# A change to a kernel

A Trainium2 kernel in Tile for eight cores. Each change is traced through the code before it is run; then its result is given, and at the end why.

## The inputs

From the reference program:

~~~python
D_MODEL = 1024
BATCH = 1
SEQ = 512
DEPTH = 2
POOL_WIDTH = D_MODEL // 4
FOURIER_WIDTH = D_MODEL // 4
ATTN_WIDTH = D_MODEL // 2
POOL_WINDOWS = (2, 4, 8, 16)
N_POOL_GROUPS = len(POOL_WINDOWS)
POOL_GROUP_DIM = POOL_WIDTH // N_POOL_GROUPS
N_FOURIER_GROUPS = 4
FOURIER_GROUP_DIM = FOURIER_WIDTH // N_FOURIER_GROUPS
ATTN_HEADS = 4
ATTN_HEAD_DIM = ATTN_WIDTH // (2 * ATTN_HEADS)
ATTN_V_DIM = 2 * ATTN_HEAD_DIM
Q_BLOCK = 128
D_FF = 2816
IN_COLS = POOL_WIDTH + FOURIER_WIDTH + 3 * ATTN_WIDTH
NORM_EPS = 1e-6
kernel_name = "hybrid_pool_fourier_diffattn_macaron_encoder"
_drawn_inputs = setup_float32
def setup_float32(seed: int = 0) -> dict:
    key = jax.random.key(0)
    ks = jax.random.split(key, 24)
    f32 = jnp.float32
    def nrm(k, shape, fan_in):
        return jax.random.normal(k, shape, f32) * (fan_in ** -0.5)
    def gain(k, shape):
        return 1.0 + 0.05 * jax.random.normal(k, shape, f32)
    return {
        "x": jax.random.normal(ks[0], (BATCH, SEQ, D_MODEL), f32),
        "ffn1_norm": gain(ks[1], (DEPTH, D_MODEL)),
        "ffn1_w_gate": nrm(ks[2], (DEPTH, D_MODEL, D_FF), D_MODEL),
        "ffn1_w_up": nrm(ks[3], (DEPTH, D_MODEL, D_FF), D_MODEL),
        "ffn1_w_down": nrm(ks[4], (DEPTH, D_FF, D_MODEL), D_FF),
        "mix_norm": gain(ks[5], (DEPTH, D_MODEL)),
        "w_in": nrm(ks[6], (DEPTH, D_MODEL, IN_COLS), D_MODEL),
        "pool_w": nrm(ks[7], (DEPTH, N_POOL_GROUPS, POOL_GROUP_DIM, POOL_GROUP_DIM), POOL_GROUP_DIM),
        "pool_scale": gain(ks[8], (DEPTH, POOL_WIDTH)),
        "fourier_w": nrm(ks[9], (DEPTH, FOURIER_WIDTH, FOURIER_WIDTH), FOURIER_WIDTH),
        "lam_q1": 0.1 * jax.random.normal(ks[10], (DEPTH, ATTN_HEAD_DIM), f32),
        "lam_k1": 0.1 * jax.random.normal(ks[11], (DEPTH, ATTN_HEAD_DIM), f32),
        "lam_q2": 0.1 * jax.random.normal(ks[12], (DEPTH, ATTN_HEAD_DIM), f32),
        "lam_k2": 0.1 * jax.random.normal(ks[13], (DEPTH, ATTN_HEAD_DIM), f32),
        "attn_head_norm": gain(ks[14], (DEPTH, ATTN_WIDTH)),
        "w_out": nrm(ks[15], (DEPTH, D_MODEL, D_MODEL), D_MODEL),
        "ffn2_norm": gain(ks[16], (DEPTH, D_MODEL)),
        "ffn2_w_gate": nrm(ks[17], (DEPTH, D_MODEL, D_FF), D_MODEL),
        "ffn2_w_up": nrm(ks[18], (DEPTH, D_MODEL, D_FF), D_MODEL),
        "ffn2_w_down": nrm(ks[19], (DEPTH, D_FF, D_MODEL), D_FF),
        "final_norm": gain(ks[20], (D_MODEL,)),
    }
def setup_float32(seed=0):
    import zlib
    import numpy as np
    out = dict(_drawn_inputs(seed))
    spreads = {}
    factors = {'lam_k1': 2.683}
    for name, (base, spread) in spreads.items():
        noise = np.random.default_rng([zlib.crc32(name.encode()), seed]).standard_normal(out[name].shape)
        drawn = base * np.exp(spread * noise) if base else spread * noise
        out[name] = __import__('jax').numpy.asarray(drawn.astype(out[name].dtype))
    for name, factor in factors.items():
        out[name] = (out[name] * factor).astype(out[name].dtype)
    return out
def setup_inputs():
    return {k: jnp.asarray(v).astype(jnp.bfloat16) for k, v in setup_float32(0).items()}
~~~

## The kernel

This version passes the check below.

~~~python
import math
import ml_dtypes
import numpy as np
import concourse.bass as bass
from concourse import mybir
F32 = mybir.dt.float32
BF = mybir.dt.bfloat16
I32 = mybir.dt.int32
AF = mybir.ActivationFunctionType
OP = mybir.AluOpType
ET = mybir.EngineType
GROUPS = [list(range(8))]
EPS = 1e-6
WINDOWS = (2, 4, 8, 16)
SLOPES = [2.0 ** (-8.0 * (i + 1) / 4) for i in range(4)]
def input_shard_spec():
    s = ("core_a", "core_b", "hbm")
    return {
        "ffn1_w_gate": (None, None, s),
        "ffn1_w_up": (None, None, s),
        "ffn1_w_down": (None, s, None),
        "ffn2_w_gate": (None, None, s),
        "ffn2_w_up": (None, None, s),
        "ffn2_w_down": (None, s, None),
    }
def _bf(a):
    return np.ascontiguousarray(a).astype(ml_dtypes.bfloat16)
def _tables():
    p = np.arange(128)
    eye = np.eye(128)
    ident = _bf(np.concatenate([eye, 0.5 * eye, np.ones((128, 128))], axis=1))
    s = np.arange(512)
    ang = 2 * np.pi * ((s[:, None] * s[None, :]) % 512) / 512
    cs = np.stack([np.cos(ang), -np.sin(ang)], 0) / math.sqrt(512)
    dft = _bf(cs.reshape(2, 4, 128, 512).transpose(2, 0, 1, 3).reshape(128, 4096))
    pool = np.zeros((4, 512, 512))
    for g, w in enumerate(WINDOWS):
        left = w // 2
        right = w - 1 - left
        for t in range(512):
            lo, hi = max(t - left, 0), min(t + right + 1, 512)
            pool[g, lo:hi, t] += 1.0 / (hi - lo)
            pool[g, t, t] -= 1.0
    band = np.zeros((4, 128, 4, 144))
    for k in range(4):
        c0, c1 = max(0, 128 * k - 8), min(512, 128 * k + 136)
        band[:, :, k, : c1 - c0] = pool[:, 128 * k : 128 * k + 128, c0:c1]
    pool = _bf(band.reshape(512, 576))
    c = np.arange(64)
    a2 = 2 * np.pi * ((c[:, None] * c[None, :]) % 64) / 64
    cc, sc = np.cos(a2) / 8.0, np.sin(a2) / 8.0
    csm = np.zeros((2, 64, 64))
    for b in range(2):
        csm[b, :, 0:32] = cc[:, 32 * b : 32 * b + 32]
        csm[b, :, 32:64] = sc[:, 32 * b : 32 * b + 32]
    csm = _bf(csm.reshape(128, 64))
    y = np.arange(1024) - 384
    win = -np.abs(p[:, None] - y[None, :]).astype(np.float32)
    bias = np.concatenate([win * sl for sl in SLOPES], axis=0).astype(np.float32)
    lam = np.zeros((2, 258), np.float32)
    for l in range(2):
        lam[l, l * 128 : (l + 1) * 128] = -1.0
        lam[l, 256] = 0.8 - 0.6 * math.exp(-0.3 * l)
        lam[l, 257] = 1.0
    return ident, dft, pool, csm, bias, lam
def kernel(tc, ins, outs):
    nc = tc.nc
    PE, ACT, DVE, SP = nc.tensor, nc.scalar, nc.vector, nc.sync
    t_id, t_dft, t_pool, t_csm, t_bias, t_lam = [
        nc.inline_tensor(a, name=n)
        for a, n in zip(_tables(), ("c_id", "c_dft", "c_pool", "c_csm", "c_bias", "c_lam"))
    ]
    rank = SP.partition_id()
    arank = ACT.partition_id()
    head, qh = rank // 2, rank % 2
    ahead, aqh = arank // 2, arank % 2
    import contextlib
    with contextlib.ExitStack() as st:
        cpool = st.enter_context(tc.sbuf_pool(name="const", bufs=1))
        wpool = st.enter_context(tc.sbuf_pool(name="work", bufs=2))
        psum = st.enter_context(tc.psum_pool(name="psum", bufs=1))
        st.enter_context(tc.manual_schedule(engines={ET.PE, ET.Activation, ET.DVE, ET.Pool, ET.SP}))
        def big(shape, dt=F32):
            return psum.tile(shape, dt, name="big", tag="big", bufs=4)
        def aux(shape, dt=F32):
            return psum.tile(shape, dt, name="aux", tag="aux", bufs=1)
        def ssum(shape, dt=F32):
            return psum.tile(shape, dt, name="ss", tag="ss", bufs=1)
        def gated(dma, on):
            if on is not None:
                tc.add_manual_dep(
                    dma.ins, on.ins.name,
                    mybir.DependencyInfo(mybir.DependencyClass.Sync, mybir.DependencyReason.DATA),
                    reason="pace",
                )
        x2 = ins["x"][0] if len(ins["x"].shape) == 3 else ins["x"]
        xo = cpool.tile([32, 2, 1024], BF, name="xo")
        ident = cpool.tile([128, 384], BF, name="ident")
        rows0 = cpool.tile([8, 128], BF, name="rows0")
        rows = cpool.tile([60, 128], BF, name="rows")
        dum = cpool.tile([1, 2], F32, name="dum")
        DVE.memset(dum[:], 0.0)
        def warm_table(func):
            ACT.activation(dum[:, 1:2], dum[:, 0:1], func)
        ACT.dma_start(out=ident[:], in_=t_id[:, :])
        SP.dma_start(out=xo[:, 0, :], in_=x2[bass.ds(rank * 32, 32), :])
        ACT.dma_start(out=rows0[:], in_=ins["ffn1_norm"][0].rearrange("(k p) -> k p", p=128))
        SP.dma_start(out=xo[:, 1, :], in_=x2[bass.ds(rank * 32 + 256, 32), :])
        nc.gpsimd.memset(rows[:], 0.0)
        warm_table(AF.Silu)
        I1 = ident[:, 0:128]
        I05 = ident[:, 128:256]
        ONES = ident[:, 256:384]
        def load_rows():
            for i, nm in enumerate(("ffn1_norm", "mix_norm", "ffn2_norm")):
                nc.gpsimd.dma_start(out=rows[i * 16 : i * 16 + 16, :], in_=ins[nm][:, :].rearrange("l (k p) -> (l k) p", p=128))
            nc.gpsimd.dma_start(out=rows[48:56, :], in_=ins["final_norm"][:].rearrange("(k p) -> k p", p=128))
        def load_rows2(on):
            gated(SP.dma_start(out=rows[56:58, :], in_=ins["attn_head_norm"][:, bass.ds(head * 128, 128)]), on)
            gated(SP.dma_start(out=rows[58:60, 0:64], in_=ins["pool_scale"][:, bass.ds(head * 64, 64)]), on)
        wg, wu, wd = {}, {}, {}
        def ffn_loads(l, f):
            wg[l, f] = cpool.tile([128, 8, 352], BF, name=f"wg{l}{f}", tag=f"wg{f}")
            wu[l, f] = cpool.tile([128, 8, 352], BF, name=f"wu{l}{f}", tag=f"wu{f}")
            wd[l, f] = cpool.tile([128, 3, 1024], BF, name=f"wd{l}{f}", tag=f"wd{f}")
            g = ins[f"ffn{f}_w_gate"][l].rearrange("(k p) c -> p k c", p=128)
            u = ins[f"ffn{f}_w_up"][l].rearrange("(k p) c -> p k c", p=128)
            d = ins[f"ffn{f}_w_down"][l]
            out = []
            for k in (0, 4):
                out.append(lambda on, k=k: gated(SP.dma_start(out=wg[l, f][:, k : k + 4, :], in_=g[:, k : k + 4, :]), on))
                out.append(lambda on, k=k: gated(SP.dma_start(out=wu[l, f][:, k : k + 4, :], in_=u[:, k : k + 4, :]), on))
            out.append(lambda on: gated(SP.dma_start(out=wd[l, f][:, 0:2, :], in_=d[0:256, :].rearrange("(k p) c -> p k c", p=128)), on))
            out.append(lambda on: gated(SP.dma_start(out=wd[l, f][0:96, 2, :], in_=d[256:352, :]), on))
            return out
        first = ffn_loads(0, 1)
        for fn in first[:2]:
            fn(None)
        win, woa, wop, wof, fw, pw = {}, {}, {}, {}, {}, {}
        def mix_alloc(l):
            win[l] = cpool.tile([128, 8, 448], BF, name=f"win{l}", tag="win")
            woa[l] = cpool.tile([128, 1024], BF, name=f"woa{l}", tag="woa")
            wop[l] = cpool.tile([64, 1024], BF, name=f"wop{l}", tag="wop")
            wof[l] = cpool.tile([128, 2, 1024], BF, name=f"wof{l}", tag="wof")
            fw[l] = cpool.tile([64, 256], BF, name=f"fw{l}", tag="fw")
            pw[l] = cpool.tile([32, 64], BF, name=f"pw{l}", tag="pw")
        def mix_loads(l):
            mix_alloc(l)
            W = ins["w_in"][l].rearrange("(k p) c -> p k c", p=128)
            WO = ins["w_out"][l]
            out = []
            for o, base, n, mul in ((128, 1024, 128, head), (0, 512, 128, head), (256, 1536, 128, head)):
                out.append(lambda on, o=o, base=base, n=n, mul=mul: gated(
                    SP.dma_start(out=win[l][:, :, o : o + n], in_=W[:, :, bass.ds(mul * n + base, n)]), on))
            def small(on):
                gated(SP.dma_start(out=win[l][:, :, 384:416], in_=W[:, :, bass.ds(rank * 32, 32)]), on)
                gated(SP.dma_start(out=win[l][:, :, 416:448], in_=W[:, :, bass.ds(rank * 32 + 256, 32)]), on)
            out.append(small)
            def wo(on):
                gated(SP.dma_start(out=fw[l][:], in_=ins["fourier_w"][l][bass.ds(head * 64, 64), :]), on)
                gated(SP.dma_start(out=pw[l][:], in_=ins["pool_w"][l].rearrange("g c d -> (g c) d")[bass.ds(rank * 32, 32), :]), on)
                gated(SP.dma_start(out=wof[l][:], in_=WO[256:512, :].rearrange("(k p) c -> p k c", p=128)), on)
            out.append(wo)
            def wo2(on):
                gated(SP.dma_start(out=wop[l][:], in_=WO[bass.ds(head * 64, 64), :]), on)
                gated(SP.dma_start(out=woa[l][:], in_=WO[bass.ds(head * 128 + 512, 128), :]), on)
            out.append(wo2)
            return out
        dft = cpool.tile([128, 2, 4, 512], BF, name="dft")
        pmat = cpool.tile([128, 4, 144], BF, name="pmat")
        csm = cpool.tile([64, 64], BF, name="csm")
        bias = cpool.tile([128, 2, 512], F32, name="bias")
        def ld_small(on):
            gated(SP.dma_start(out=csm[:], in_=t_csm[bass.ds(qh * 64, 64), :]), on)
        def ld_bias(on):
            for h in range(2):
                gated(SP.dma_start(out=bias[:, h, :], in_=t_bias[bass.ds(head * 128, 128), bass.ds((384 - 256 * h) - qh * 128, 512)]), on)
        def ld_dft(on, i):
            gated(SP.dma_start(out=dft[:, i], in_=t_dft[:, i * 2048 : (i + 1) * 2048].rearrange("p (k t) -> p k t", k=4)), on)
        def ld_pool(on):
            gated(SP.dma_start(out=pmat[:], in_=t_pool[bass.ds(head * 128, 128), :].rearrange("p (k t) -> p k t", k=4)), on)
        res = [psum.tile([128, 8, 32], F32, name=f"res{h}", bufs=1) for h in range(2)]
        gcol0 = cpool.tile([128, 8], F32, name="gcol0")
        for h in range(2):
            if h == 1:
                tp0 = ssum([128, 8], BF)
                PE.transpose(tp0[:], rows0[:], I1[0:8, 0:8])
                DVE.tensor_copy(gcol0[:], tp0[:])
            for d in range(8):
                PE.matmul(res[h][:, d, :], xo[:, h, d * 128 : (d + 1) * 128], I1[0:32, 0:32],
                          start=(d == 0), stop=(d == 7), skip_group_check=True)
        gcol = cpool.tile([128, 60], F32, name="gcol")
        def gains():
            tp = aux([128, 60], BF)
            PE.transpose(tp[:], rows[:], I1[0:60, 0:60])
            DVE.tensor_copy(gcol[:], tp[:])
            DVE.tensor_scalar(out=gcol[:, 48:56], in0=tp[:, 48:56], scalar1=0.375, scalar2=None, op0=OP.mult)
        hT = [cpool.tile([128, 8, 8, 32], BF, name=f"hT{h}") for h in range(2)]
        recv = [cpool.tile([128, 8, 256], BF, name=f"recv{h}") for h in range(2)]
        send = [cpool.tile([128, 8, 8, 32], BF, name=f"send{h}") for h in range(2)]
        class Block:
            def __init__(self, outs_):
                self.outs = outs_
                self.cm = tc.collective(replica_groups=GROUPS, shared_outs=outs_, sems=len(outs_))
                self.cc = self.cm.__enter__()
                self.left = len(outs_)
            def fire(self, i, in_ap, **kw):
                sem = self.cc.sems[i]
                inc = self.cc.remote_dma_broadcast_einops(self.outs[i], in_ap, remote_sem=sem, **kw)
                self.cc.wait_inc(sem, inc, acquire=[self.outs[i]])
                self.left -= 1
                if self.left == 0:
                    self.cm.__exit__(None, None, None)
        def keep_warm(n, dst=None):
            t = big([128, 512]) if dst is None else dst
            for _ in range(n):
                PE.matmul(t[:, 0:256], ONES, ident[:, 0:256], start=True, stop=True, skip_group_check=True)
        def flat(t):
            return t.rearrange("p a b c -> p a (b c)")
        def flat4(t):
            return t.rearrange("p a b c -> p (a b c)")
        hTq = [flat4(hT[h][:]).rearrange("p (q r k i) -> p q r k i", q=2, r=8, k=8) for h in range(2)]
        sendq = [[flat4(send[h][:])[:, q * 1024 : (q + 1) * 1024].rearrange("p (s d i) -> p s d i", s=8, d=8) for q in range(2)] for h in range(2)]
        recvq = [[recv[h][:].rearrange("p a b -> p (a b)")[:, q * 1024 : (q + 1) * 1024].rearrange("p (r f) -> p r f", r=8) for q in range(2)] for h in range(2)]
        A2A = dict(rearrange="R p S f -> S p R f")
        AG = dict(repeat="R p f -> S p R f")
        state = {}
        def open_chain(h):
            state["blk"] = Block([recv[h][:], flat(hT[h][:])])
        def fire_a2a(h, i=0):
            state["blk"].fire(i, flat(send[h][:]), **A2A)
        def reduce_in(h, scale_ap):
            def go():
                for r in range(8):
                    PE.matmul(res[h][:].rearrange("p a b -> p (a b)"), scale_ap, recv[h][:, r, :],
                              start=False, stop=(r == 7), skip_group_check=True)
            return go
        def reduce_pre(h, scale_ap):
            box = {}
            def add():
                box["t"] = wpool.tile([128, 4, 256], BF, name="radd", bufs=1)
                DVE.tensor_tensor(out=box["t"][:], in0=recv[h][:, 0:4, :], in1=recv[h][:, 4:8, :], op=OP.add)
            def go():
                for r in range(4):
                    PE.matmul(res[h][:].rearrange("p a b -> p (a b)"), scale_ap, box["t"][:, r, :],
                              start=False, stop=(r == 3), skip_group_check=True)
            return add, go
        def reduce_q(h, q, scale_ap):
            for r in range(8):
                mm = PE.matmul(res[h][:, :, q * 16 : q * 16 + 16], scale_ap, recvq[h][q][:, r, :],
                               start=False, stop=(r == 7), skip_group_check=True)
            return mm
        def rsqrt_steps(src, scale, n, eps=EPS, parts=128, ready=False):
            t = wpool.tile([128, 5, n], F32, name=f"rq{n}")
            v, y, a, b, r = (t[:parts, i] for i in range(5))
            steps = []
            if ready:
                v = src
            else:
                steps.append(lambda: DVE.tensor_scalar(out=v, in0=src, scalar1=scale, scalar2=eps, op0=OP.mult, op1=OP.add))
            steps.append(lambda: DVE.tensor_scalar(out=y.bitcast(I32), in0=v.bitcast(I32), scalar1=-0.5, scalar2=float(0x5F3759DF), op0=OP.mult, op1=OP.add))
            if n == 1:
                steps.append(lambda: DVE.tensor_scalar(out=a, in0=y, scalar1=y, scalar2=v, op0=OP.mult, op1=OP.mult))
            else:
                steps.append(lambda: DVE.tensor_tensor(out=b, in0=y, in1=y, op=OP.mult))
                steps.append(lambda: DVE.tensor_tensor(out=a, in0=b, in1=v, op=OP.mult))
            steps.append(lambda: DVE.scalar_tensor_tensor(out=b, in0=a, scalar=-10.0 / 3.0, in1=a, op0=OP.add, op1=OP.mult))
            steps.append(lambda: DVE.scalar_tensor_tensor(out=r, in0=b, scalar=5.0, in1=y, op0=OP.add, op1=OP.mult))
            return steps, r
        def rsqrt(src, scale, shape, **kw):
            steps, r = rsqrt_steps(src, scale, shape[1], **kw)
            for fn in steps:
                fn()
            return r
        rb = cpool.tile([128, 256], F32, name="rb")
        rbv = rb[:].rearrange("p (r i) -> p r i", r=8)
        def norm_pieces(h, gc, gt=None, idx=1):
            box = {}
            def p1():
                xg = wpool.tile([128, 8, 32], F32, name="xg")
                sq = wpool.tile([128, 8, 32], BF, name="sq")
                ACT.activation(sq[:], res[h][:], AF.Square)
                DVE.tensor_tensor(out=xg[:], in0=res[h][:], in1=(gt or gcol)[:, gc : gc + 8].unsqueeze(2).to_broadcast([128, 8, 32]), op=OP.mult)
                box.update(sq=sq, xg=xg)
            def p2():
                ss = ssum([128, 32])
                for d in range(8):
                    PE.matmul(ss[:], ONES, box["sq"][:, d, :], start=(d == 0), stop=(d == 7))
                rs = rsqrt(ss[:], 1.0 / 1024, [128, 32])
                hh = wpool.tile([128, 8, 32], BF, name="hh")
                DVE.scalar_tensor_tensor(out=hh[:], in0=box["xg"][:], scalar=0.375, in1=rs.unsqueeze(1).to_broadcast([128, 8, 32]), op0=OP.mult, op1=OP.mult)
                state["blk"].fire(idx, hh[:].rearrange("p a b -> p (a b)"), **AG)
            return p1, p2, box
        def gain16(gc):
            return gcol[:, gc : gc + 8].unsqueeze(2).to_broadcast([128, 8, 16])
        def norm_q(h, q, gc, idx):
            box = {}
            r_ = res[h][:, :, q * 16 : q * 16 + 16]
            def p1():
                box["xg"] = wpool.tile([128, 8, 16], F32, name="xg16")
                box["sq"] = wpool.tile([128, 8, 16], BF, name="sq16")
                ACT.activation(box["sq"][:], r_, AF.Square)
                DVE.tensor_tensor(out=box["xg"][:], in0=r_, in1=gain16(gc), op=OP.mult)
            def sums():
                ss = ssum([128, 16])
                for d in range(8):
                    PE.matmul(ss[:], ONES, box["sq"][:, d, :], start=(d == 0), stop=(d == 7))
                steps, rs = rsqrt_steps(ss[:], 1.0 / 1024, 16)
                def last_step():
                    hh = wpool.tile([128, 8, 16], BF, name="hh16")
                    DVE.scalar_tensor_tensor(out=hh[:], in0=box["xg"][:], scalar=0.375, in1=rs.unsqueeze(1).to_broadcast([128, 8, 16]), op0=OP.mult, op1=OP.mult)
                    state["blk"].fire(idx, hh[:].rearrange("p a b -> p (a b)"), **AG)
                return steps + [last_step]
            return p1, sums
        def late_q(h, gc, idx):
            box = {}
            def p1(q):
                xg = wpool.tile([128, 8, 16], BF, name="xgb16")
                DVE.tensor_tensor(out=xg[:], in0=res[h][:, :, q * 16 : q * 16 + 16], in1=gain16(gc), op=OP.mult)
                state["blk"].fire(idx + q, xg[:].rearrange("p a b -> p (a b)"), **AG)
                if q == 1:
                    box["sq"] = wpool.tile([128, 8, 32], BF, name="sq")
                    ACT.activation(box["sq"][:], res[h][:], AF.Square)
            def p2():
                ss = ssum([128, 32])
                for d in range(8):
                    PE.matmul(ss[:], ONES, box["sq"][:, d, :], start=(d == 0), stop=(d == 7))
                rs = rsqrt(ss[:], 1.0 / 1024, [128, 32])
                state["blk"].fire(idx + 2, rs, **AG)
            return p1, p2
        def late_norm(h, gc, gt=None, idx=0):
            box = {}
            def p1():
                xg = wpool.tile([128, 8, 32], BF, name="xgb")
                sq = wpool.tile([128, 8, 32], BF, name="sq")
                box["xg"] = DVE.tensor_tensor(out=xg[:], in0=res[h][:], in1=(gt or gcol)[:, gc : gc + 8].unsqueeze(2).to_broadcast([128, 8, 32]), op=OP.mult)
                state["blk"].fire(idx, xg[:].rearrange("p a b -> p (a b)"), **AG)
                ACT.activation(sq[:], res[h][:], AF.Square)
                box["sq"] = sq
            def p2():
                ss = ssum([128, 32])
                for d in range(8):
                    PE.matmul(ss[:], ONES, box["sq"][:, d, :], start=(d == 0), stop=(d == 7))
                rs = rsqrt(ss[:], 1.0 / 1024, [128, 32])
                state["blk"].fire(idx + 1, rs, **AG)
            return p1, p2, box
        ev = {"n": 0}
        def evac(out, in_):
            ev["n"] += 1
            if ev["n"] % 2:
                return DVE.tensor_copy(out, in_)
            return ACT.activation(out, in_, AF.Copy)
        state["blk"] = Block([flat(hT[0][:]), rbv, flat(hT[1][:])])
        p1, p2, box = late_norm(0, 0, gt=gcol0)
        p1()
        p2()
        for fn in first[2:4]:
            fn(box["xg"])
        p1, p2, _ = norm_pieces(1, 0, gt=gcol0, idx=2)
        p1()
        p2()
        keep_warm(5)
        load_rows()
        for fn in first[4:]:
            fn(box["xg"])
        last = {"mm": None}
        def MM(*a, **k):
            last["mm"] = PE.matmul(*a, **k)
            return last["mm"]
        ffn_act = {}
        def ffn_units(l, f, h, late=False, qin=False, qout=False):
            units = []
            act = wpool.tile([128, 3, 256], BF, name="act")
            ffn_act[0] = act
            rhs = (lambda k: hTq[h].rearrange("p q r k i -> p r q k i")[:, :, :, k, :]) if qin else (lambda k: hT[h][:, :, k, :])
            def gate(ft):
                M = 128 if ft < 2 else 96
                box = {}
                def part(which, k0):
                    def go():
                        if "pg" not in box:
                            box["pg"] = big([128, 2, 256])
                        w = (wg if which == 0 else wu)[l, f]
                        for k in range(k0, k0 + 4):
                            MM(box["pg"][:M, which, :], w[:, k, ft * 128 : ft * 128 + M], rhs(k),
                               start=(k == 0 and (which == 0 or not late)), stop=(k == 7), skip_group_check=True)
                        if which == 1 and k0 == 4:
                            sil = wpool.tile([128, 256], BF, name="sil")
                            if late:
                                gu = wpool.tile([128, 2, 256], F32, name="gu")
                                for i in range(2):
                                    DVE.scalar_tensor_tensor(out=gu[:M, i], in0=box["pg"][:M, i, :], scalar=0.375, in1=rb[:M], op0=OP.mult, op1=OP.mult)
                                g_, u_ = gu[:M, 0], gu[:M, 1]
                            else:
                                g_, u_ = box["pg"][:M, 0, :], box["pg"][:M, 1, :]
                            ACT.activation(sil[:M], g_, AF.Silu)
                            DVE.tensor_tensor(out=act[:M, ft, :], in0=sil[:M], in1=u_, op=OP.mult)
                    return go
                if late and ft == 0:
                    return [part(0, 0), part(1, 0), part(0, 4), part(1, 4)]
                return [part(0, 0), part(0, 4), part(1, 0), part(1, 4)]
            pos = {}
            def down(j, fts):
                def go():
                    if j not in pos:
                        pos[j] = (aux if j == 0 else big)([128, 2, 256])
                    po = pos[j]
                    for i in range(2):
                        d = 2 * j + i
                        for ft in fts:
                            K = 128 if ft < 2 else 96
                            MM(po[:, i, :], wd[l, f][:K, ft, d * 128 : (d + 1) * 128], act[:K, ft, :],
                               start=(ft == 0 and i == 0), stop=(ft == 2 and i == 1), skip_group_check=True)
                    if 2 not in fts:
                        return
                    dst = send[h][:, :, 2 * j : 2 * j + 2, :].rearrange("p s d i -> p d s i")
                    src = po[:].rearrange("p d (s i) -> p d s i", s=8)
                    evac(dst, src)
                return go
            def down_q(q, jj, fts):
                def go():
                    if (q, jj) not in pos:
                        pos[q, jj] = (aux if (q, jj) == (0, 0) else big)([128, 4, 128])
                    pt = pos[q, jj]
                    for i in range(4):
                        d = 4 * jj + i
                        for ft in fts:
                            K = 128 if ft < 2 else 96
                            MM(pt[:, i, :], wd[l, f][:K, ft, d * 128 : (d + 1) * 128],
                               act[:K, ft, :].rearrange("p (s i) -> p s i", s=8)[:, :, q * 16 : q * 16 + 16],
                               start=(ft == 0 and i == 0), stop=(ft == 2 and i == 3), skip_group_check=True)
                    if 2 in fts:
                        evac(sendq[h][q][:, :, 4 * jj : 4 * jj + 4, :].rearrange("p s d i -> p d s i"), pt[:].rearrange("p d (s i) -> p d s i", s=8))
                        if jj == 1:
                            state["blk"].fire(q, flat(sendq[h][q]), **A2A)
                return go
            for ft in range(3):
                units += gate(ft)
            if qout:
                return units + [down_q(0, 0, (0, 1)), down_q(0, 1, (0, 1)), down_q(1, 0, (0, 1)), down_q(0, 0, (2,)), down_q(0, 1, (2,)),
                                down_q(1, 0, (2,)), down_q(1, 1, (0, 1, 2))]
            if late:
                return units + [down(j, (0, 1)) for j in range(4)] + [down(j, (2,)) for j in range(4)]
            units += [down(0, (0, 1)), down(1, (0, 1)), down(2, (0, 1)), down(0, (2,)), down(1, (2,)), down(2, (2,)), down(3, (0, 1, 2))]
            return units
        def run(units, inserts):
            for i, u in enumerate(units):
                for fn in inserts.get(i, ()):
                    fn()
                u()
            for i in sorted(inserts):
                if i >= len(units):
                    for fn in inserts[i]:
                        fn()
        def paced(loads, positions, inserts):
            for fn, p in zip(loads, positions):
                inserts.setdefault(p, []).append(lambda fn=fn: fn(last["mm"]))
        def chain_inserts(h, sc, gc, at=(5, 7, 9), idx=1):
            p1, p2, _ = norm_pieces(h, gc, idx=idx)
            add, red = reduce_pre(h, sc)
            return {at[0]: [add], at[1]: [red, p1], at[2]: [p2]}
        lamt = cpool.tile([2, 258], F32, name="lamt")
        lv = cpool.tile([2, 4, 64], BF, name="lv")
        nlam = [cpool.tile([128, 1], F32, name=f"nlam{l}") for l in range(2)]
        w2 = [cpool.tile([96, 1024], BF, name=f"w2{l}") for l in range(2)]
        hns = cpool.tile([128, 2], F32, name="hns")
        def lam_setup():
            ACT.dma_start(out=lamt[:], in_=t_lam[:, :])
            for i, nm in enumerate(("lam_q1", "lam_k1", "lam_q2", "lam_k2")):
                ACT.dma_start(out=lv[:, i, :], in_=ins[nm][:, :])
        lsum = cpool.tile([2, 4], F32, name="lsum")
        def lam_exp():
            for i in range(2):
                lp = wpool.tile([2, 64], F32, name="lp")
                DVE.tensor_tensor(out=lp[:], in0=lv[:, 2 * i, :], in1=lv[:, 2 * i + 1, :], op=OP.mult)
                DVE.tensor_reduce(out=lsum[:, i : i + 1], in_=lp[:], axis=mybir.AxisListType.X, op=OP.add)
            ACT.activation(lsum[:, 2:4], lsum[:, 0:2], AF.Exp)
        def lam_fin():
            DVE.tensor_tensor(out=lsum[:, 0:1], in0=lsum[:, 2:3], in1=lsum[:, 3:4], op=OP.subtract)
            DVE.tensor_tensor(out=lsum[:, 1:2], in0=lsum[:, 0:1], in1=lamt[:, 256:257], op=OP.add)
            for l in range(2):
                lam_init = 0.8 - 0.6 * math.exp(-0.3 * l)
                DVE.tensor_scalar(out=hns[:, l : l + 1], in0=gcol[:, 56 + l : 57 + l], scalar1=0.375 * (1.0 - lam_init), scalar2=None, op0=OP.mult)
        def lam_spread():
            for l in range(2):
                pl = big([128, 1])
                PE.matmul(pl[:], lamt[:, l * 128 : (l + 1) * 128], lsum[:, 1:2], start=True, stop=True)
                DVE.tensor_copy(nlam[l][:], pl[:])
        pts = cpool.tile([64, 32], BF, name="pts")
        mts = cpool.tile([128, 2, 64], BF, name="mts")
        def prep_a(l):
            pt = big([64, 32], BF)
            PE.transpose(pt[:], pw[l][:], I1[0:32, 0:32])
            mt = big([128, 2, 64])
            for k in range(2):
                PE.matmul(mt[:, k, :], fw[l][:, k * 128 : (k + 1) * 128], csm[:], start=True, stop=True)
            DVE.tensor_scalar(out=pts[:], in0=pt[:], scalar1=gcol[0:64, 58 + l : 59 + l], scalar2=None, op0=OP.mult)
            DVE.tensor_copy(mts[:], mt[:])
        def prep_b(l, ns):
            for n in ns:
                pg = big([96, 512])
                for k in range(2):
                    PE.matmul(pg[0:64, :], mts[:, k, :], wof[l][:, k, n * 512 : (n + 1) * 512], start=(k == 0), stop=(k == 1))
                PE.matmul(pg[64:96, :], pts[:], wop[l][:, n * 512 : (n + 1) * 512], start=True, stop=True)
                ACT.activation(w2[l][:, n * 512 : (n + 1) * 512], pg[:], AF.Copy)
        kT = cpool.tile([128, 512], BF, name="kT")
        qT = cpool.tile([128, 2, 128], BF, name="qT")
        vu = cpool.tile([128, 4, 192], BF, name="vu")
        zT = cpool.tile([96, 512], BF, name="zT")
        oT = [cpool.tile([128, 128], BF, name=f"oT{h}") for h in range(2)]
        ppid = PE.partition_id()
        def mixer(l, early=()):
            warm_table(AF.Exp)
            hcs, S, pr, st_ = {}, {}, {}, {}
            zb = {}
            def win_k(h):
                pk = big([128, 256])
                for k in range(8):
                    MM(pk[:], win[l][:, k, 128:256], hT[h][:, :, k, :], start=(k == 0), stop=(k == 7))
                ACT.activation(kT[:, h * 256 : (h + 1) * 256], pk[:], AF.Copy)
            def win_kq(q):
                if q == 0:
                    zb["k"] = big([128, 256])
                pk = zb["k"]
                for k in range(8):
                    MM(pk[:, q * 128 : q * 128 + 128], win[l][:, k, 128:256], hTq[1][:, q, :, k, :], start=(q == 0 and k == 0), stop=(q == 1 and k == 7), skip_group_check=True)
                if q == 1:
                    ACT.activation(kT[:, 256:512].rearrange("p (r q i) -> p q r i", r=8, q=2), pk[:].rearrange("p (q r i) -> p q r i", q=2, r=8), AF.Copy)
            def win_c(h):
                hc = wpool.tile([128, 8, 256], BF, name="hc")
                DVE.tensor_copy(hc[:].rearrange("p k (r i) -> p k r i", r=8), hT[h][:].rearrange("p r k i -> p k r i"))
                hcs[h] = hc
            def win_cq(q):
                if q == 0:
                    hcs[1] = wpool.tile([128, 8, 256], BF, name="hc")
                DVE.tensor_copy(hcs[1][:].rearrange("p k (r q i) -> p k r q i", r=8, q=2)[:, :, :, q, :], hTq[1][:, q].rearrange("p r k i -> p k r i"))
            def win_q(h):
                pq = big([128, 128])
                for k in range(8):
                    if h == 0:
                        rhs = hT[0][:, bass.ds((ppid % 2) * 4, 4), k, :]
                    else:
                        rhs = hTq[1].rearrange("p q r k i -> p r q k i")[:, bass.ds((ppid % 2) * 4, 4), :, k, :]
                    MM(pq[:], win[l][:, k, 0:128], rhs, start=(k == 0), stop=(k == 7))
                ACT.activation(qT[:, h, :], pq[:], AF.Copy, scale=0.125)
            def win_v(h, t, ks=range(8)):
                if t == 0 and ks[0] == 0:
                    zb["v", h] = (ssum if h else big)([128, 2, 192])
                pv = zb["v", h]
                for k in ks:
                    MM(pv[:, t, :], hcs[h][:, k, t * 128 : t * 128 + 128], win[l][:, k, 256:448], start=(k == 0), stop=(k == 7), skip_group_check=True)
            def evac_v(h):
                DVE.tensor_copy(vu[:, 2 * h : 2 * h + 2, :], zb["v", h][:])
            def four(t0, t1, copy=True):
                if "z" not in zb:
                    zb["z"] = aux([96, 512])
                z = zb["z"]
                for a, lo, m in ((0, 160, dft[:, 0]), (32, 160, dft[:, 1]), (64, 128, None)):
                    for t in range(t0, t1):
                        c0, c1 = (0, 512) if m is not None else (max(0, 128 * t - 8), min(512, 128 * t + 136))
                        MM(z[a : a + 32, c0:c1], vu[:, t, lo : lo + 32], pmat[:, t, 0 : c1 - c0] if m is None else m[:, t, :],
                           start=(t == 0), stop=(t == 3), skip_group_check=True)
                if t1 == 4 and copy:
                    ACT.activation(zT[:], z[:], AF.Copy)
            def score(h):
                for j in range(2):
                    s = big([128, 512])
                    MM(s[:], qT[64 * j : 64 * j + 64, h, :], kT[64 * j : 64 * j + 64, :], start=True, stop=True)
                    S[h, j] = s
            def smax(h, j):
                if j == 0:
                    st_[h] = wpool.tile([128, 8], F32, name="stt")
                stt = st_[h]
                sb = wpool.tile([128, 512], F32, name=f"sb{j}")
                DVE.tensor_tensor_reduce(out=sb[:], in0=S[h, j][:], in1=bias[:, h, :], scale=-1.0, scalar=3.0e38,
                                         op0=OP.add, op1=OP.min, accum_out=stt[:, j : j + 1])
                pr[h, j, "sb"] = sb
            def sexp(h, j):
                stt = st_[h]
                sb = pr[h, j, "sb"]
                p = wpool.tile([128, 512], BF, name=f"p{j}")
                ACT.activation(p[:], sb[:], AF.Exp, bias=stt[:, j : j + 1], scale=-1.0, accum_out=stt[:, 2 + j : 3 + j])
                pr[h, j] = p
            def pre_coef(h):
                stt = st_[h]
                return [
                    lambda: DVE.tensor_scalar(out=stt[:, 6:7], in0=stt[:, 2:3], scalar1=nlam[l][:], scalar2=None, op0=OP.mult),
                    lambda: DVE.tensor_scalar(out=stt[:, 7:8], in0=stt[:, 2:3], scalar1=stt[:, 2:3], scalar2=EPS, op0=OP.mult, op1=OP.mult),
                ]
            def coef(h):
                stt = st_[h]
                cd = wpool.tile([128, 128], BF, name="cd")
                pr[h, "d"] = cd
                return [
                    lambda: DVE.reciprocal(stt[:, 4:5], stt[:, 3:4]),
                    lambda: DVE.tensor_scalar(out=cd[:], in0=I1, scalar1=stt[:, 6:7], scalar2=stt[:, 4:5], op0=OP.mult, op1=OP.mult),
                ]
            def ptr(h, j):
                if j == 0:
                    pr[h, "t"] = (aux if h else big)([128, 4, 128])
                for t in range(4):
                    MM(pr[h, "t"][:, t, :], pr[h, j][:, t * 128 : (t + 1) * 128], I1 if j == 0 else pr[h, "d"][:],
                       start=(j == 0 and t == 0), stop=(j == 1 and t == 3), skip_group_check=True)
            def pcopy(h):
                pT = wpool.tile([128, 4, 128], BF, name="pT")
                ACT.activation(pT[:], pr[h, "t"][:], AF.Copy)
                pr[h, "T"] = pT
            def pv(h):
                if h == 0:
                    pr["o"] = ssum([128, 4, 128])
                o = pr["o"][:, h, :]
                for t in range(4):
                    MM(o, pr[h, "T"][:, t, :], vu[:, t, 0:128], start=(t == 0), stop=(t == 3), skip_group_check=True)
            def osq(h):
                sq = wpool.tile([128, 128], F32, name="osq")
                pr[h, "ss"] = wpool.tile([128, 1], F32, name="oss")
                ACT.activation(sq[:], pr["o"][:, h, :], AF.Square, accum_out=pr[h, "ss"][:])
            def onorm(h, fill=(), hold=False):
                stt = st_[h]
                v = wpool.tile([128, 1], F32, name="ov")
                DVE.tensor_scalar(out=v[:], in0=pr[h, "ss"][:], scalar1=1.0 / 128, scalar2=stt[:, 7:8], op0=OP.mult, op1=OP.add)
                steps, rr = rsqrt_steps(v[:], None, 1, ready=True)
                on = wpool.tile([128, 128], BF, name="on")
                pr[h, "n"] = on
                steps.append(lambda: DVE.tensor_scalar(out=on[:], in0=pr["o"][:, h, :], scalar1=rr, scalar2=None, op0=OP.mult))
                fill = list(fill)
                if hold:
                    pr[h, "last"] = steps.pop()
                for fn in steps:
                    if fill:
                        fill.pop(0)()
                    fn()
            def osel(h):
                ot = pr["o"][:, 2 + h, :]
                MM(ot, pr[h, "n"][:], I1, start=True, stop=True, skip_group_check=True)
                ACT.activation(oT[h][:], ot, AF.Copy)
            po = {}
            def wout_lin(h, js):
                for j in js:
                    po[h, j] = big([128, 2, 256])
                    for i in range(2):
                        d = 2 * j + i
                        MM(po[h, j][:, i, :], w2[l][:, d * 128 : (d + 1) * 128], zT[:, h * 256 : (h + 1) * 256],
                           start=(i == 0), stop=False, skip_group_check=True)
            def wout_att(h, js):
                for j in js:
                    for i in range(2):
                        d = 2 * j + i
                        MM(po[h, j][:, i, bass.ds((ppid % 2) * 128, 128)], woa[l][:, d * 128 : (d + 1) * 128], oT[h][:], start=False, stop=(i == 1), skip_group_check=True)
                    (DVE.tensor_copy if j == 3 else ACT.copy)(send[h][:, :, 2 * j : 2 * j + 2, :].rearrange("p s d i -> p d s i"), po[h, j][:].rearrange("p d (s i) -> p d s i", s=8))
            def wout_lin_q(q):
                for jj in range(2):
                    po[q, jj] = big([128, 4, 128])
                    for i in range(4):
                        d = 4 * jj + i
                        MM(po[q, jj][:, i, :], w2[l][:, d * 128 : (d + 1) * 128], zT[:, 0:256].rearrange("p (r q i) -> p q r i", r=8, q=2)[:, q],
                           start=(i == 0), stop=False, skip_group_check=True)
            def wout_att_q(q):
                for jj in range(2):
                    for i in range(4):
                        d = 4 * jj + i
                        MM(po[q, jj][:, i, bass.ds((ppid % 2) * 64, 64)], woa[l][:, d * 128 : (d + 1) * 128], oT[0][:].rearrange("p (r q i) -> p q r i", r=4, q=2)[:, q],
                           start=False, stop=(i == 3), skip_group_check=True)
                    dst = sendq[0][q][:, :, 4 * jj : 4 * jj + 4, :].rearrange("p s d i -> p d s i")
                    src = po[q, jj][:].rearrange("p d (s i) -> p d s i", s=8)
                    if jj:
                        ACT.activation(dst, src, AF.Copy)
                    else:
                        DVE.tensor_copy(dst, src)
                state["blk"].fire(q, flat(sendq[0][q]), **A2A)
            if l == 0:
                lam_exp()
            win_c(0)
            win_k(0)
            for fn in early:
                fn(last["mm"])
            prep_a(l)
            if l == 0:
                lam_fin()
            DVE.tensor_scalar(out=woa[l][:], in0=woa[l][:], scalar1=hns[:, l : l + 1], scalar2=None, op0=OP.mult)
            win_q(0)
            reduce_q(1, 0, I05)
            n0 = norm_q(1, 0, l * 8 + 16, 2)
            n1 = norm_q(1, 1, l * 8 + 16, 3)
            n0[0]()
            win_v(0, 0, range(4))
            s0 = n0[1]()
            win_v(0, 0, range(4, 8))
            for fn in s0[:3]:
                fn()
            reduce_q(1, 1, I05)
            n1[0]()
            for fn in s0[3:4]:
                fn()
            win_v(0, 1, range(4))
            s1 = n1[1]()
            win_v(0, 1, range(4, 8))
            for a, b in ((4, 0), (5, 1), (6, 2)):
                s0[a]()
                s1[b]()
            for fn in s1[3:]:
                fn()
            evac_v(0)
            prep_b(l, (0, 1))
            if l == 0:
                lam_spread()
            win_cq(0)
            win_kq(0)
            win_cq(1)
            win_kq(1)
            nxt = ffn_loads(l, 2)
            for fn in nxt:
                fn(last["mm"])
            win_q(1)
            score(0)
            smax(0, 0)
            sexp(0, 0)
            smax(0, 1)
            sexp(0, 1)
            score(1)
            smax(1, 0)
            sexp(1, 0)
            win_v(1, 0)
            win_v(1, 1)
            state["blk"] = Block([recvq[0][0], recvq[0][1], flat(hTq[0][:, 0]), flat(hTq[0][:, 1]), rbv, recv[1][:], flat(hT[1][:])])
            ptr(0, 0)
            pa, pb = pre_coef(0)
            for fn in [pa] + coef(0) + [pb]:
                fn()
            four(0, 1)
            evac_v(1)
            smax(1, 1)
            ptr(0, 1)
            four(1, 2)
            pcopy(0)
            four(2, 3)
            pv(0)
            four(3, 4, False)
            osq(0)
            sexp(1, 1)
            four(4, 4)
            onorm(0, pre_coef(1) + coef(1))
            keep_warm(12)
            osel(0)
            wout_lin_q(0)
            wout_att_q(0)
            wout_lin_q(1)
            wout_att_q(1)
            ptr(1, 0)
            ptr(1, 1)
            pcopy(1)
            wout_lin(1, (0, 1))
            pv(1)
            osq(1)
            p1, p2 = late_q(0, l * 8 + 32, 2)
            idle = pr[1, "t"][:].rearrange("p a b -> p (a b)")
            reduce_q(0, 0, I1)
            p1(0)
            onorm(1, hold=True)
            wout_lin(1, (2, 3))
            reduce_q(0, 1, I1)
            p1(1)
            pr[1, "last"]()
            keep_warm(8, idle)
            osel(1)
            p2()
            keep_warm(1, idle)
            wout_att(1, range(4))
            warm_table(AF.Silu)
            fire_a2a(1, 5)
        lam_setup()
        outg = cpool.tile([32, 8, 1024], BF, name="outg")
        def open_quarters(outs_):
            state["blk"] = Block([recvq[1][0], recvq[1][1]] + outs_)
        for l in range(2):
            ins_ = {}
            if l == 0:
                ml = mix_loads(0)
                paced(ml[:4] + [load_rows2], (0, 1, 2, 3, 4), ins_)
            else:
                ins_ = chain_inserts(1, I05, l * 8)
                paced(ml[3:], (2, 2, 3), ins_)
            ins_.setdefault(12, []).append(lambda: open_chain(0))
            run(ffn_units(l, 1, 0, late=(l == 0)), ins_)
            fire_a2a(0)
            ins_ = {5: [gains]} if l == 0 else {}
            for k, v in chain_inserts(0, I05, l * 8 + 16).items():
                ins_.setdefault(k, []).extend(v)
            early = []
            if l == 0:
                paced([ml[4], ml[5], ld_small], (2, 3, 3), ins_)
                early = [ld_bias, lambda on: ld_dft(on, 0), lambda on: ld_dft(on, 1), ld_pool]
            ins_.setdefault(12, []).append(lambda: open_quarters([flat(hTq[1][:, 0]), flat(hTq[1][:, 1])]))
            run(ffn_units(l, 1, 1, qout=True), ins_)
            mixer(l, early)
            ins_ = chain_inserts(1, I1, l * 8 + 32, idx=6, at=(6, 8, 10))
            if l == 0:
                ins_[12] = [lambda: open_chain(0)]
                paced(ffn_loads(1, 1), (2, 3, 4, 5, 6, 7), ins_)
            else:
                def open_last():
                    state["blk"] = Block([recv[0][:], outg[:]])
                ins_[12] = [open_last]
            run(ffn_units(l, 2, 0, late=True, qin=True), ins_)
            fire_a2a(0)
            if l == 0:
                ins_ = chain_inserts(0, I05, 8)
                ml = mix_loads(1)
                paced(ml[:3], (2, 2, 3), ins_)
                ins_.setdefault(12, []).append(lambda: open_chain(1))
                run(ffn_units(l, 2, 1), ins_)
                fire_a2a(1)
        o2 = outs[0][0] if len(outs[0].shape) == 3 else outs[0]
        outd = [cpool.tile([32, 8, 512], BF, name=f"outd{q}") for q in range(2)]
        def fin_a(h, t0, n):
            sq = wpool.tile([128, 8, n], BF, name=f"fsq{n}")
            xg = wpool.tile([128, 8, n], BF, name=f"fxg{n}")
            r_ = res[h][:, :, t0 : t0 + n]
            ACT.activation(sq[:], r_, AF.Square)
            DVE.tensor_tensor(out=xg[:], in0=r_, in1=gcol[:, 48:56].unsqueeze(2).to_broadcast([128, 8, n]), op=OP.mult)
            return sq, xg
        def fin_b1(sq, xg, n):
            ss = ssum([n, 1])
            for d in range(8):
                PE.matmul(ss[:], sq[:, d, :], ONES[:, 0:1], start=(d == 0), stop=(d == 7))
            tf = [big([n, 5, 128], BF), big([n, 3, 128], BF)]
            for d in range(8):
                PE.transpose(tf[d // 5][:, d % 5, :], xg[:, d, :], I1)
            return tf, ss
        def fin_b2(ss, n):
            return rsqrt(ss[:], 1.0 / 1024, [n, 1], parts=n)
        def fin_b3(tf, rs2, n):
            ho = wpool.tile([n, 1024], BF, name=f"ho{n}", bufs=1 if n == 32 else 2)
            ACT.activation(ho[:, 640:1024], tf[1][:].rearrange("p a b -> p (a b)"), AF.Copy, scale=rs2)
            dv = DVE.tensor_scalar(out=ho[:, 0:640], in0=tf[0][:].rearrange("p a b -> p (a b)"), scalar1=rs2, scalar2=None, op0=OP.mult)
            return ho, dv
        fbox = {}
        def fin_0a():
            reduce_in(0, I05)()
            fbox["a"] = fin_a(0, 0, 32)
        def fin_0():
            tf, ss = fin_b1(*fbox["a"], 32)
            ho, _ = fin_b3(tf, fin_b2(ss, 32), 32)
            state["blk"].fire(1, ho[:], **AG)
        run(ffn_units(1, 2, 1, qout=True), {6: [fin_0a], 8: [fin_0], 12: [lambda: open_quarters([outd[0][:], outd[1][:]])]})
        for q in range(2):
            mm = reduce_q(1, q, I05)
        gated(SP.dma_start(out=o2[0:256, :].rearrange("(r i) d -> i r d", r=8), in_=outg[:]), mm)
        sq, xg = fin_a(1, 0, 32)
        ss = ssum([32, 1])
        for d in range(8):
            PE.matmul(ss[:], sq[:, d, :], ONES[:, 0:1], start=(d == 0), stop=(d == 7))
        tf = [big([32, 4, 128], BF) for _ in range(2)]
        for d in range(8):
            PE.transpose(tf[d // 4][:, d % 4, :], xg[:, d, :], I1)
        rs = fin_b2(ss, 32)
        for q in range(2):
            hd = wpool.tile([32, 512], BF, name="hd")
            src = tf[q][:].rearrange("p a b -> p (a b)")
            if q == 0:
                DVE.tensor_scalar(out=hd[:], in0=src, scalar1=rs, scalar2=None, op0=OP.mult)
            else:
                ACT.activation(hd[:], src, AF.Copy, scale=rs)
            state["blk"].fire(2 + q, hd[:], **AG)
        for q in range(2):
            SP.dma_start(out=o2[256:512, q * 512 : (q + 1) * 512].rearrange("(r i) d -> i r d", r=8), in_=outd[q][:])
~~~

## The check

Each version is built for the chip and then run in the instruction-level simulator with its race detector on. The run must end, and the outputs must be finite and agree with the reference within bounds. A version can fail by a data race, a semaphore race, a deadlock, NaN or inf, wrong values, a read of memory that it has not written, or a refusal by the build. The simulator fills memory that was never written with NaN and refuses most reads of bytes that still belong to an earlier tile. Tile gives a tile its slot at its first write; tiles of one tag take their slots in the order in which the code first writes them, while other ready work may be reordered; a deadlock over slots is found when the kernel is built. The race detector takes semaphore waits and drains, with what follows from them, as order. Queue order serves between TensorE's matmuls and transposes, except in the row-tile case below; on another engine it does not order a compute instruction's write after an earlier compute instruction's read, whatever the distance. It also counts as data races, when nothing orders them, two engines on one PSUM bank and 32-partition quadrant, reads included; two matmuls from different row tiles of one tiling mode into one bank and quadrant; and two Pool instructions in which different Q7 cores both read or both write the same 16 partitions, the cores being counted from each operand's start partition. A wait on an engine's compute instruction covers its earlier compute instructions. Most reads of SBUF or PSUM bytes last written under another tensor's name are refused, padding included.

## Change 1, to the kernel above

~~~diff
--- before.py
+++ after.py
@@ -322,7 +322,7 @@
                     box["sq"] = wpool.tile([128, 8, 32], BF, name="sq")
                     ACT.activation(box["sq"][:], res[h][:], AF.Square)
             def p2():
-                ss = ssum([128, 32])
+                ss = aux([128, 32])
                 for d in range(8):
                     PE.matmul(ss[:], ONES, box["sq"][:, d, :], start=(d == 0), stop=(d == 7))
                 rs = rsqrt(ss[:], 1.0 / 1024, [128, 32])
@@ -764,7 +764,6 @@
             keep_warm(8, idle)
             osel(1)
             p2()
-            keep_warm(1, idle)
             wout_att(1, range(4))
             warm_table(AF.Silu)
             fire_a2a(1, 5)
~~~

### Trace

1. The diff, hunk by hunk.
 - Hunk 1, `p2` of `late_q`: `ss = ssum([128, 32])` becomes `ss = aux([128, 32])`. It touches PSUM tags `ss` and `aux` (one slot each), eight matmuls, and the DVE read inside `rsqrt`.
 - Hunk 2, in `mixer`: `keep_warm(1, idle)` after `p2()` goes. It touches one PE matmul into `idle`, a view of `pr[1, "t"]`.

2. Where is `late_q` used? Only in `mixer`: `p1, p2 = late_q(0, l * 8 + 32, 2)`, so once per layer. `late_norm` has its own `p2` and keeps `ssum`. `aux` is defined at the top of `kernel` with the same signature as `ssum`, so the name resolves.

3. PSUM space. `res0` and `res1` take 2 banks, `big` 4, `aux` 1, `ss` 1, making 8. The new tile is 32 × 4 = 128 bytes per partition in a tag that already holds `[128, 4, 128]` F32, 2048 bytes. The total stays at 8 banks.

4. Sequence of `aux` tiles around the mixer. `down_q(0, 0)` of the second half of ffn1 takes it. Then `zb["z"] = aux([96, 512])` is first written in `four(0, 1)` and last read by `ACT.activation(zT[:], z[:], AF.Copy)` in `four(4, 4)`. Then `pr[1, "t"]` is first written in `ptr(1, 0)`. Next comes the new `ss`, first written at `p2()`. After that comes `pos[0]` of `ffn_units(l, 2, 0, late=True)`, at unit 12. `gains` also uses `aux`, but only inside layer 0's ffn1, before the mixer.

5. Does anything touch `pr[1, "t"]` after `ss` takes its slot? Its accessors are `ptr(1, 0)`, `ptr(1, 1)`, `pcopy(1)` and `keep_warm(8, idle)`, all written before `p2()`. The one later accessor was `keep_warm(1, idle)`, exactly the line hunk 2 removes. With that line left in, `ss` would have waited for a release placed behind it on PE; with it gone, the release depends only on earlier work.

6. Can the slot wait form a cycle? PE order is `keep_warm(8, idle)`, the `osel(1)` matmul, eight `ss` matmuls, `wout_att(1, ...)`. `ss` needs `pcopy(1)` on ACT, which `pv(1)` already needed, and the eight warm matmuls earlier on PE. The matmuls also need `box["sq"]`, the ACT Square of `p1(1)`, which waits on `reduce_q(0, 1, I1)`, earlier on PE. No edge points forward.

7. Same-bank accesses. The warm matmuls use `ONES` with 128 rows, and so do the `ss` matmuls; both are PE with a full row tile, where queue order serves. `pcopy(1)` read the bank on ACT before `keep_warm(8, idle)` overwrote it, so that write-after-read already carries a wait. The DVE read of `ss` follows the last matmul through a data dependency. The next PE write, `down(0, (0, 1))`, waits for the release of `ss`, hence for that DVE read.

8. Values: the `d == 0` matmul has `start=True`. The Trainium skill's PSUM page says this clears the written-bits over the whole bank on the quadrants written and overwrites. The remnants of the warm matmuls are therefore not added, and all 128 × 32 elements are written under the new tile's own name before `rsqrt` reads them.

9. What wait disappears from the `ss` tag? Formerly `ss` could begin only once `pr["o"]` was released, that is after `ACT.activation(oT[h][:], ot, AF.Copy)` in `osel(1)`. Does anything rely on it? `wout_att(1)` reads `oT[1]` and has its own dependency on that copy. The o bank and the `aux` bank are different, so PE writing `ss` while ACT reads `ot` is no bank conflict. The next `ssum`, in `norm_pieces` at insert 10 of ffn2, now waits for `pr["o"]` directly; its readers `osq`, `onorm` and the `osel` copies are all earlier.

10. Removed matmul: its waits were on PE-only predecessors plus `pcopy(1)`, already covered by the eight before it. Its output was read by nobody. `wout_att(1)` now follows the `ss` matmuls; it writes `big` banks, a different tag.

11. The collective: `state["blk"].fire(idx + 2, rs, **AG)` is still index 4 (`rbv`), between the two fires of `p1` and `fire_a2a(1, 5)`. The seven outs and their order are untouched. An earlier `rs` still falls after the Block was opened, and this core's previous readers of `rb` are far earlier.

12. Weighing: no fault was found. The riskiest new access is the first `ss` matmul into the bank of `pr[1, "t"]`; it is closed by the removal of `keep_warm(1, idle)` together with `pcopy(1)` and `keep_warm(8, idle)` preceding it. The version is expected to pass.

Verdict before the run: it passes the check (chance of passing: 94 in 100).

### Result

The version passed the check.

## Why change 1 passed

A near version deadlocked:

~~~text
concourse.bass_interp.DeadlockException: Deadlock detected!
Tile aux_948 (needed by I-949, InstMatmult from kernel.py::327) is waiting for a slot of tag 'aux' (without tag= or offset=, a tile's tag is its name) of pool 'psum' (bufs=1); all of that tag's slots are held by aux_873.
If the tiles on a line above must be live at the same time, raise bufs= for their tag or give some of them another tag.
Core 0, ins I-950, InstMatmult from kernel.py::327 deadlocked waiting for instruction I-949, InstMatmult from kernel.py::327 to start in instruction I-950
[cut]
~~~

From that version to this one:

~~~diff
--- before.py
+++ after.py
@@ -765,5 +765,4 @@
             osel(1)
             p2()
-            keep_warm(1, idle)
             wout_att(1, range(4))
             warm_table(AF.Silu)
~~~

The easiest place to break was the handover of the one-slot tag `aux` (`bufs=1`). `ss = aux([128, 32])` in `p2` of `late_q` can take the slot only after the last access to its holder. That holder is `pr[1, "t"]`, of which `idle` is a view. In this version its last accesses are `pcopy(1)` and `keep_warm(8, idle)`, both written before `p2()`, so the release hangs on earlier work only and the wait always ends.

The near version differs by one line, `keep_warm(1, idle)` after `p2()`. That matmul still uses the old tile, yet it stands behind the `ss` matmuls on PE's queue. The slot waits for that matmul, and the matmul waits for the first `ss` matmul.

Its message says the same: `aux_948`, needed by I-949, an InstMatmult, waits for the slot held by `aux_873`, and I-950 waits for I-949 to start. By the first hunk's line numbers, line 327 is the `PE.matmul(ss[:], ...)` of `p2`, so `aux_948` is `ss`. The tag has one slot and its tiles are first written in code order, so the holder `aux_873` is the tile just before it, `pr[1, "t"]`. The rule comes from the message and the check's text: a tile gets its slot at its first write and needs the earlier holder released. By the check's text such a deadlock is found when the kernel is built, before any simulated run.

On a chip. No chip run of this version is shown, and a pass in the simulator leaves that open.

The trace in hindsight. The forecast was right. Step 5 decided it: `keep_warm(1, idle)` was the last access to `pr[1, "t"]` behind `p2()`, and its removal lets the slot go. Step 6 follows by showing that no edge points forward.

The counts hold: 2 + 4 + 1 + 1 = 8 banks, `down` starting at unit 12, and `rbv` at index 4 of seven outputs.

Step 11 argued only from the open Block and this core's readers of `rb`, while the broadcast also writes peers' copies. The pass settles that doubt for the simulator, along with the lost wait on `pr["o"]` in step 9. No step rested on left-out lines.

To carry over. When a tile moves to a one-slot tag, list every access to that tag's previous tile, views such as `idle` included, and check that none is written after the new tile's first write on the same in-order engine.
